# A change to a kernel

A Trainium2 kernel in raw Bass. Each change is traced through the code before it is run; then its result is given, and at the end why.

## The inputs

From the reference program:

~~~python
D_MODEL = 1024
BATCH = 1
SEQ = 512
DEPTH = 2
GRID_W = 64
CTX_LEN = 256
EXPAND = 2
D_INNER = EXPAND * D_MODEL
HG_HEAD_DIM = 128
HG_HEADS = D_INNER // HG_HEAD_DIM
HG_STREAMS = 5
FT_GROUPS = 8
FT_GROUP_DIM = D_INNER // FT_GROUPS
CHUNK = 64
N_MIXERS = 2
N_HGRN = (DEPTH + 1) // 2
N_FOURIER = DEPTH // 2
EPS = 1e-6
DEPTH_2 = 1
N_META = 16
D_RNN = 1024
N_RNN_HEADS = 4
RNN_HEAD_DIM = D_RNN // N_RNN_HEADS
RNN_CONV_WIDTH = 4
RG_LRU_C = 8.0
D_CONV = 1024
CONV_WIDTH = 31
D_FF = 2816
FFN_RESIDUAL_WEIGHT = 0.5
IN_SIZES = (D_RNN, D_RNN, D_CONV, D_CONV, D_MODEL, D_MODEL)
IN_TOTAL = sum(IN_SIZES)
IN_SPLITS = tuple(int(v) for v in np.cumsum(IN_SIZES)[:-1])
_drawn_inputs = setup_inputs
def setup_inputs(seed=0):
    out = dict(first_inputs(seed))
    for name, value in second_inputs(seed + 1).items():
        if name != "x":
            out[name + "_2"] = value
    return out
def setup_inputs(seed=0):
    import zlib
    import numpy as np
    out = dict(_drawn_inputs(seed))
    spreads = {}
    factors = {'ctx': 7.924,
     'c_ctx': 8.0,
     'ada_b': 4.779,
     'norm_g': 3.14,
     'hg_lb_logits': 6.511,
     'hg_norm_g': 4.358,
     'ffn1_norm_2': 6.461,
     'mix_norm_2': 6.388,
     'b_in_2': 9.824,
     'rnn_conv_b_2': 12.127,
     'rg_b_a_2': 61.123,
     'rg_b_x_2': 49.451,
     'conv_dw_b_2': 64.0,
     'conv_ln_g_2': 61.368,
     'conv_ln_b_2': 200.0,
     'conv_b_proj_2': 200.0,
     'ffn2_norm_2': 21.987,
     'final_norm_2': 21.067}
    for name, (base, spread) in spreads.items():
        noise = np.random.default_rng([zlib.crc32(name.encode()), seed]).standard_normal(out[name].shape)
        drawn = base * np.exp(spread * noise) if base else spread * noise
        out[name] = __import__('jax').numpy.asarray(drawn.astype(out[name].dtype))
    for name, factor in factors.items():
        out[name] = (out[name] * factor).astype(out[name].dtype)
    return out
~~~

## The kernel

This version passes the check below. Parts that the changes do not touch are left out, as marked.

~~~python
from contextlib import ExitStack
import numpy as np
import concourse.bass as bass
from concourse import mybir
F32 = mybir.dt.float32
F32R = mybir.dt.float32r
I32 = mybir.dt.int32
ALU = mybir.AluOpType
ACT = mybir.ActivationFunctionType
ds = bass.ds
P = 128
D = 1024
KD = D // P
E = 2048
HEADS = E // P
T = 512
# ... lines 17 to 19 left out
TA = TC + T
AT = TA // P
GROUPS = 8
META = 16
TM = META + T
HALF = TM // 2
NW = TM + META
# ... lines 27 to 29 left out
IN_HALVES = ("f2c",)
# ... lines 31 to 33 left out
EARLY = 4
Z_BANK = 2
BLOCKS_TO_FT = HEADS * 6 + 2 * KD
BLOCKS_TO_OUT = BLOCKS_TO_FT + 4 * GROUPS
OUT_ORDER = [BLOCKS_TO_OUT + 2 * m + n for n in range(2) for m in range(EARLY)]
LATE = 2
EPS = 1e-6
LEVELS = 7
BLK = KD * P
BF = 258
# ... lines 44 to 49 stand in the diff
          ("b_in", 48), ("rw", RW * KD), ("rb", KD), ("b_a", KD), ("b_x", KD), ("lam", KD),
          ("dw", DW * KD), ("dwb", KD), ("ln_g", KD), ("ln_b", KD), ("cpb", KD), ("ffn2_g", KD),
          ("out_g", KD)]
VEC = {}
_at = 0
# ... lines 55 to 69 left out
    def wait(self, lag=0):
        self.eng.wait_ge(self.sem, self.i * self.per + self.base + self.n - lag)
    def link(self, instruction):
        self.mark(instruction)
        self.wait()
    def enter(self, i, per):
        self.base += self.n
        self.n, self.i, self.per = 0, i, per
    def leave(self, trips):
        assert self.n == self.per, f"{self.sem.name}: {self.n} signals an iteration, not {self.per}"
        self.base += trips * self.per
        self.n, self.i, self.per = 0, 0, 0
class Region:
    def __init__(self, nc, start):
        self.nc, self.at, self.start = nc, start, start
    def take(self, name, shape, dt=F32):
        size = int(np.prod(shape[1:])) * 4
        tensor = self.nc.alloc_sbuf_tensor_at(name, shape, dt, offset=self.at)
        self.at += (size + 31) // 32 * 32
        return tensor
# ... lines 90 to 102 left out
def halves(ap):
    return ap.rearrange("p (a b) -> p a b", a=2)
def program(nc, wts, ada_in, gate_in, x_in, ctx_in, meta_in, vec_in, mask_in, ident_in, dft_in, chan_in, out):
    nblocks = wts.shape[0]
    with ExitStack() as top:
# ... lines 108 to 114 left out
        ones_d = g.take("ones_d", [P, P])
        ones_h = g.take("ones_h", [P, P], F32R)
        ident = g.take("ident", [P, P])
        eps = g.take("eps", [P, 1])
        zero = g.take("zero", [P, 1])
# ... lines 120 to 125 stand in the diff
        scale = g.take("scale", [P, 3, KD])
        csil = g.take("csil", [P, KD, 2])
        lbt = g.take("lbt", [P, 6, 2 * HEADS])
        rgc = g.take("rgc", [P, 8, KD])
# ... lines 130 to 170 left out
        x1 = f.take("x1", [P, KD, T])
        n1 = {k: f.take(f"n1_{k}", [P, 2 if k == "tmp" else 1, T]) for k in ("sum", "sq", "tmp")}
# ... lines 173 to 194 left out
        n2 = {k: b.take(f"n2_{k}", [P, 2 if k == "tmp" else 1, TM]) for k in ("sum", "sq", "tmp")}
        n_start = b.at
        n_hi, n_lo = b.take("n_hi", [P, KD, NW], F32R), b.take("n_lo", [P, KD, NW], F32R)
        assert b.at <= r.at
        m = g.over()
        m.at = n_start
# ... lines 201 to 224 left out
        ps = top.enter_context(nc.psum_tensor("ps", [P, 8, T], F32))
# ... lines 226 to 254 left out
        osq_cut = sem("osq_cut")
        z_taken = sem("z_taken")
        kept_s, early_done = sem("kept_hi_done"), sem("early_done")
        def residual_sems(tag):
# ... lines 259 to 267 stand in the diff
        h_folded, z_out, cos_done = sem("h_folded"), sem("z_out"), sem("cos_done")
        p_hi_done, p_split = sem("p_hi_done"), sem("p_split")
        pe_ft, act_ft, dve_ft = sem("pe_ft"), sem("act_ft"), sem("dve_ft")
        dft_split = {e: sem(f"dft_split_{e}") for e in ("act", "dve")}
        ffn = {}
        for f_ in ("f1", "f2"):
            sems = {k: sem(f"{f_}_{k}") for k in ("scaled", "gate", "up", "product", "hi", "lo")}
            ffn |= {f"{f_}{c}": (sems, n_ * 8) for n_, c in enumerate("abc")}
        RP = {t: {"res": sem(f"{t}_res")} for t in ("f1a", "f1b", "f2a", "f2b")}
        half_done = {t: sem(f"{t}_half_done") for t in IN_HALVES}
        mx_acc, mx_act, mx_dve = sem("mx_acc"), sem("mx_act"), sem("mx_dve")
        ln_pe, ln_act, ln_dve, ln_sum = sem("ln_pe"), sem("ln_act"), sem("ln_dve"), sem("ln_sum")
        ln_norm, ln_silu, ln_hi, ln_lo = [sem(f"ln_{n}") for n in ("norm", "silu", "hi", "lo")]
        YA = {"res": sem("projection_read")}
        mg_sum, mg_hi_s, mg_lo_s = sem("mg_sum"), sem("mg_hi_done"), sem("mg_lo_done")
        PE_U, ACT_U, DVE_U = 2 * KD, 2 * KD, 2 * KD + 1
        nf_hi, nf_lo = y_lo[:, 0:KD], y_lo[:, KD:2 * KD]
        def col(name, j, n=1):
            return vec[:, ds(VEC[name] + j, n)]
        def row(t, j):
            return t[:, j] if isinstance(j, int) else t[:, ds(j, 1)].rearrange("p a n -> p (a n)")
        def tree(l):
            if l == 0:
                return f_st[:]
            at = TA - (TA >> (l - 1))
# ... lines 293 to 299 left out
        def hinted(eng, first, end):
            return nc.Fori(first, end, engines=[eng.engine], hint_back_edge=True)
# ... lines 302 to 304 left out
            def enter(self, i, per):
                self.i, self.per = i, per
            def leave(self, trips):
                self.base += trips * self.per
                self.i = self.per = 0
# ... lines 310 to 316 left out
        def _(sp):
            sp.dma_start(vec[:], vec_in).then_inc(vec_in_s, 16)
            for n, (dst, a, b_) in enumerate(ADA_LOADS):
                sp.dma_start(dst, ada_in[a:b_].rearrange("b p n -> p b n")).then_inc(ada_loaded[n], 16)
# ... lines 321 to 339 left out
            done = BLOCKS_TO_OUT + len(OUT_ORDER)
# ... lines 341 to 352 left out
        def _(pool):
# ... lines 354 to 378 left out
            pool.dma_start(x1[:], x_in).then_inc(x1_in_s, 16)
# ... lines 380 to 385 left out
        def _(pe):
# ... lines 387 to 393 left out
            def take(k):
                s, use = st.slot(k)
                pe.wait_ge(lo_ready[s], use + 2)
                return s
# ... lines 398 to 403 left out
            def whole(hi, lo, a=0, b=T):
                return lambda k: ([hi[:, k, a:b]], [lo[:, k, a:b]])
            def halved(hi, lo):
                return lambda k: ([hi[:, k, 0:HALF], hi[:, k, HALF:TM]],
                                  [lo[:, k, 0:HALF], lo[:, k, HALF:TM]])
            def bank2(b):
                return [ps[:, b, 0:HALF], ps[:, b + 1, 0:HALF]]
            def mean(N, n, src, added=None, bank=6):
                if added:
                    pe.wait_ge(added["add"], KD + 1)
                else:
                    pe.wait_ge(N["sum"], 1)
                if n == TM:
                    for q in range(2):
                        last = nc.tensor.matmul(ps[:, 6 + q, 0:HALF], ones_d[:], src[:, q * HALF:(q + 1) * HALF],
                                                start=True, stop=True)
# ... lines 420 to 425 stand in the diff
            pe.sem_inc(w_used[1], 1)
            pe.sem_inc(gate_used, 1)
            pe.wait_ge(consts_set, 1)
            pe.wait_ge(small["act"], 1)
            for n, (raw_, a, b_) in enumerate(ADA_LOADS):
                pe.wait_ge(ada_loaded[n], 16)
                for k in range(KD):
                    if n == 1 and k == KD - 2:
                        mean(N0, T, st_sum[:, 0])
# ... lines 435 to 437 left out
                if n == 1:
                    mean(N0C, TC, st_sum[:, 1], bank=5)
# ... lines 440 to 445 left out
            pe.wait_ge(N0C["root"], 1)
            def tile(t):
                return slice(t * P, (t + 1) * P)
            def as_cut(N, xs, earlier=0):
                def of(k):
                    pe.wait_ge(N["lo"], k + 1 + earlier)
# ... lines 452 to 454 left out
            def begin_output():
# ... lines 456 to 461 left out
                at, half = k // EARLY * KD, (KD - (LATE if k >= EARLY else 0)) // 2
# ... lines 463 to 474 left out
            def pe_head(i, j):
# ... lines 476 to 528 left out
                def diagonal():
# ... lines 530 to 537 left out
                def level(l):
# ... lines 539 to 551 left out
                    for t in range(TT):
                        cs, n = (half_tiles(t), HALF_TILE) if l == LEVELS - 1 else (quarter_tiles(t), QUARTER)
                        for x, keys in enumerate(cs):
                            at = cs[x ^ 1] if l >= LEVELS - 2 else keys
# ... lines 556 to 625 left out
            pe.wait_ge(kept_s, EARLY)
# ... lines 627 to 634 left out
            def residual(R, trips, nb, xs, n, nk=KD, done=0):
                with hinted(pe, 0, trips) as i:
                    st.enter(i, 2 * nb)
                    for a in range(2):
                        o = bank2(2 * a) if n == TM else [ps[:, 2 * a]]
                        for q in range(nb):
                            s = take(a * nb + q)
                            if q == 0:
                                pe.wait_ge(R["res"], i * 2 + (done + a + 1))
                            tiles(s, o, xs, range(q * KD, q * KD + nk), q == 0, q == nb - 1
                                  ).then_inc(w_used[s], 1)
                st.leave(trips)
            for i in range((KD - EARLY) // 2):
                st.enter(0, 4)
                for a in range(2):
                    for q in range(2):
                        s = take(a * 2 + q)
                        if q == 0:
                            pe.wait_ge(RC["res"], (3, 5, 7, 8)[i * 2 + a])
# ... lines 654 to 660 stand in the diff
                tiles(s, [ps[:, k]], whole(nf_hi, nf_lo), range(KD), True, True).then_inc(w_used[s], 1)
            def turn(c):
                pe.wait_ge(h_folded, c + 1)
                for t in range(TT):
                    last = nc.tensor.transpose(ps[:, 4, tile(t)], h_fold[:, tile(t)], ident[:])
                last.then_inc(pe_ft, 1)
            def over_tokens(c):
                pe.wait_ge(dft_split["dve"], 1)
                pe.wait_ge(dve_ft, c * 2 + 2)
                for t in range(TT):
                    part, m_ = divmod(t, FOLD)
                    o, at = ((ps[:, 6, 0:BF], slice(0, BF)), (ps[:, 7, 0:HALF_T], slice(HALF_T, T)))[part]
                    last = three([o], t_hi[:, tile(t)], t_lo[:, tile(t)],
                                 [F_hi[:, m_, at]], [F_lo[:, m_, at]], m_ == 0, m_ == FOLD - 1)
# ... lines 675 to 678 left out
            for n in range(KD + second):
                if n < KD:
                    done = tiles(s0, [ps[:, 0]], xs, [n], n == 0, n == KD - 1, n)
                    if n == KD - 1:
                        done.then_inc(w_used[s0], 1)
                if n >= second:
# ... lines 685 to 687 left out
                    done = tiles(s1, [ps[:, 1]], xs, [k], k == 0, k == KD - 1, k)
            done.then_inc(w_used[s1], 1)
# ... lines 690 to 760 left out
            def mean_of_half(N, n, half):
                c = n // 2
                pe.wait_ge(N["sum"], half + 1)
                nc.tensor.matmul(ps[:, 6 + half, 0:c], ones_d[:], n2["sum"][:, 0, half * c:(half + 1) * c],
                                 start=True, stop=True).then_inc(N["mean"], 1)
# ... lines 766 to 768 left out
            def last_rows(R, N, done, h_, n, count):
                st.enter(0, 2)
                s = []
                for half in range(2):
                    xs = half_of(*h_, half, n)
                    for a in range(2):
                        if half == 0:
                            s.append(take(a))
                            pe.wait_ge(R["res"], KD - 2 + a + 1)
                        last = tiles(s[a], [ps[:, 2 * a + half, 0:n // 2]], xs, range(count), True, True)
                        last.then_inc(w_used[s[a]] if half else done, 1)
# ... lines 780 to 782 left out
            def feed_forward(tags, before_, N, last_tag, n, x_, h_, late_mean, N_next):
# ... lines 784 to 791 left out
                def one(S, i, before, xs):
                    st.enter(i, 2)
                    for k, reader in ((0, "scaled"), (1, "up")):
                        s = take(k)
                        pe.wait_ge(before_R["res"], KD + 1 + k)
                        pe.wait_ge(S[reader], i + (before + 1))
                        o = bank2(2 * k) if halves_ else [ps[:, 2 * k]]
                        tiles(s, o, inner if k else xs, range(KD), True, True).then_inc(w_used[s], 1)
                before_R = before_
                for tag, count in zip(tags, FF_GROUPS):
                    S, before = ffn[tag]
                    early = 0 if before else 1
                    if early:
                        one(S, 0, 0, first)
                        if halves_:
                            pe.wait_ge(RF["add"], KD + 1)
                            nc.tensor.matmul(ps[:, 4], ones_d[:], n1["sum"][:, 0], start=True, stop=True
                                             ).then_inc(NFIN["mean"], 1)
                        st.leave(1)
                    with hinted(pe, 0, count - early) as i:
                        one(S, i, before + early, inner)
# ... lines 813 to 815 left out
                    if tag in half_done:
                        residual(R, KD // 2 - 1, 1, as_cut(S, hs, before + 1), n, count)
                        last_rows(R, N_next, half_done[tag], h_, n, count)
                        continue
                    residual(R, KD // 2, 1, as_cut(S, hs, before + 1), n, count)
                    pe.wait_ge(R["res"], KD + (2 if tag == tags[-1] else 1))
# ... lines 822 to 828 stand in the diff
                    s = take(k)
                    if k in WIDE:
                        p_ = WIDE.index(k)
                        pe.wait_ge(mx_acc, i * 14 + 3 + (WIDE[p_ - 2] if p_ > 1 else WIDE[p_ - 2] - 14))
                        xs = halved(n_hi, n_lo) if k < 6 else whole(n_hi, n_lo, META, TM)
                        o = bank2(2 * (p_ % 2)) if k < 6 else [ps[:, 2 * (p_ % 2)]]
                        tiles(s, o, xs if k else as_cut(NMIX, xs), range(KD), True, True).then_inc(w_used[s], 1)
# ... lines 836 to 848 left out
            def rnn_out(ks, aside=None):
                st.enter(0, len(ks))
                for n, k in enumerate(ks):
                    if k < 4:
                        pe.wait_ge(mx_acc, KD // 2 * 14 + min(2, k + 1))
                    else:
                        pe.wait_ge(YA["res"], 2 + k - 3)
# ... lines 856 to 864 left out
            def ln_mean(bank, n, src):
                pe.wait_ge(ln_sum, n)
                nc.tensor.matmul(ps[:, bank], ones_d[:], src, start=True, stop=True).then_inc(ln_pe, 1)
# ... lines 868 to 873 left out
            pe.wait_ge(YA["res"], 7)
            xs, second = as_cut({"lo": ln_lo}, whole(v_hi, v_lo)), KD // 2
            s0 = take(0)
            for n in range(KD + second):
                if n < KD:
                    done = tiles(s0, [ps[:, 0]], xs, [n], n == 0, n == KD - 1, n)
                    if n == KD - 1:
                        done.then_inc(w_used[s0], 1)
                if n >= second:
                    k = n - second
                    if k == 0:
                        pe.wait_ge(YA["res"], 8)
                        s1 = take(1)
                    done = tiles(s1, [ps[:, 2]], xs, [k], k == 0, k == KD - 1, k)
            done.then_inc(w_used[s1], 1)
# ... lines 889 to 892 left out
            for a in range(2):
                pe.wait_ge(YA["res"], 2 * KD + 1 + a)
# ... lines 895 to 902 left out
        def _(act):
# ... lines 904 to 906 left out
            def cut(k, n=BLK):
# ... lines 908 to 910 left out
                run(w_hi[:, s, 0:n], w_raw[:, s, 0:n], ACT.Copy).then_inc(hi_ready[s], 1)
            def after(k, n=BLK):
                st.wait_done(act, k)
                cut(k + 2, n)
            def fetch_root():
                run(unused[:], eps[:], ACT.Sqrt)
# ... lines 917 to 922 stand in the diff
                    run(hi(k), tmp(k), ACT.Identity, bias=shift(k)).then_inc(N["hi"], 1)
            def squares(R, src, sq):
                for k in range(KD):
                    if k > 1:
                        act.wait_ge(R["add"], k - 1)
                    run(sq(k), src(k), ACT.Square).then_inc(R["sq"], 1)
            def square_one(R, m_, src, sq, credit):
                act.wait_ge(R["res"], m_ + (1 + credit))
                act.wait_ge(R["add"], m_ + 2)
                run(sq, src, ACT.Square).then_inc(R["sq"], 1)
# ... lines 933 to 944 left out
            def copy_ada(n):
                act.wait_ge(ada_part, n + 1)
                run(ada_row[:, n], ps[0:2, n], ACT.Copy).then_inc(ada_copied, 1)
# ... lines 948 to 957 left out
            def first_hi(N, hi, src, n):
                for k in range(KD):
                    act.wait_ge(N["tmp"], k + 1)
                    run(hi(k), src(k), ACT.Identity, bias=ada0[:, k, n:n + 1], scale=scale[:, n, k:k + 1]
                        ).then_inc(N["hi"], 1)
# ... lines 963 to 965 left out
            def act_head(i, j, f):
# ... lines 967 to 970 left out
                def early_after(k):
# ... lines 972 to 974 left out
                    if EARLY <= k + 2 < 2 * EARLY:
                        s, use = st.slot(k + 2)
                        act.wait_ge(w_loaded[s], use * 16 + 16)
                        run(kept_hi[:, k + 2 - EARLY], w_raw[:, s, BLK - LATE * P:BLK], ACT.Copy).then_inc(kept_s, 1)
# ... lines 979 to 1031 left out
                def weave_queries(l):
# ... lines 1033 to 1039 left out
                    run(kept_queries(l)[:], woven(Q, 0, T, 2 ** l, 1), ACT.Copy).then_inc(q_woven, 1)
# ... lines 1041 to 1045 left out
                def root_of_output(of):
                    if of is not None:
                        act.wait_ge(pe_scan, of * PE_SCAN + 18)
                        run(rt[:], ps[:, 5], ACT.Sqrt, bias=eps[:]).then_inc(act_scan, 1)
                def cut_output():
                    if f is not None:
                        act.wait_ge(y_ready, f + 1)
                        run(row(y_hi, f), ytmp[:], ACT.Copy).then_inc(y_hi_ready, 1)
# ... lines 1054 to 1097 left out
            with hinted(act, 0, HEADS - 2) as f:
                st.enter(f, 6)
                act_head(f + 2, f + 1, f)
            st.leave(HEADS - 2)
            st.enter(0, 2 * EARLY)
# ... lines 1103 to 1119 stand in the diff
                    st.leave(trips)
                else:
                    with hinted(act, 0, trips - 1) as i:
                        st.enter(i, 2 * nb)
                        one(i)
                    st.leave(trips - 1)
                    one_last = trips - 1
                    for a in range(2):
                        if sums:
# ... lines 1129 to 1138 stand in the diff
                run(row(z_rows, i * 2 + k), ps[:, k], ACT.Silu).then_inc(z_out, 1)
            def turned_hi(c):
                act.wait_ge(pe_ft, c * 2 + 1)
                run(t_hi[:], ps[:, 4], ACT.Copy).then_inc(act_ft, 1)
            def frequencies_hi(c):
                act.wait_ge(pe_ft, c * 2 + 2)
                run(row(g_hi, c)[:, HALF_T + 1:T], ps[:, 7, 1:HALF_T], ACT.Copy)
                act.wait_ge(cos_done, c + 1)
                run(row(g_hi, c)[:, 0:HALF_T + 1], p_cos[:], ACT.Copy).then_inc(act_ft, 1)
# ... lines 1148 to 1150 left out
            run(F_hi[:], F_raw[:], ACT.Copy).then_inc(dft_split["act"], 1)
            gate_row(0, 1)
            act.wait_ge(chan_in_s, 16)
            run(C_hi[:], C_raw[:], ACT.Copy).then_inc(dft_split["act"], 1)
# ... lines 1155 to 1170 left out
            def act_group(i, j):
                def spectrum_hi(a):
# ... lines 1173 to 1177 left out
                    run(p_hi[:, a], ps[:, a], ACT.Copy).then_inc(p_hi_done, 1)
                def odd_part(m_):
                    if j is not None:
                        act.wait_ge(pe_ft, j * 2 + (PE_U + 1 + m_))
                        run(o_sb[:, m_], ps[:, 5 + 2 * m_, 0:256], ACT.Copy).then_inc(act_ft, 1)
                def output_hi(m_):
                    if j is not None:
                        act.wait_ge(dve_ft, j * 4 + (DVE_U + 1 + 2 * m_))
                        run(row(y_hi, j * 2 + m_), yg[:], ACT.Copy).then_inc(act_ft, 1)
# ... lines 1187 to 1207 left out
            def raw_residual(R, N, blocks, src, hi, gain, sq):
                st.enter(0, sum(blocks))
                done = 0
                for m_, nb in enumerate(blocks):
                    for k in range(done, done + nb):
                        after(k)
                    done += nb
                    act.wait_ge(R["res"], m_ + 3)
                    run(hi(m_), src(m_), ACT.Identity, bias=zero[:], scale=gain(m_)).then_inc(N["hi"], 1)
                    act.wait_ge(R["add"], m_ + 1)
                    run(sq, src(m_), ACT.Square).then_inc(R["sq"], 1)
                st.leave(1)
            act.wait_ge(meta_scaled, 1)
            run(xg_hi[:, :, 0:META], meta_g[:], ACT.Copy).then_inc(meta_hi, 1)
            raw_residual(RF, NF1, (1,) * EARLY + (2,) * (KD - EARLY), lambda m_: row(x1, m_),
                         lambda m_: row(xg_hi, m_)[:, META:TM],
                         lambda m_: fgain[:, ds(m_, 1)], n1["sq"][:, 0])
            fetch_root()
# ... lines 1226 to 1233 stand in the diff
                def one(S, j, before, passed):
                    i = j + passed
                    st.enter(j, 2)
                    after(0)
                    act.wait_ge(S["scaled"], i + (before + 2))
                    run(gated[:, 0:n], gated[:, 0:n], ACT.Silu).then_inc(S["gate"], 1)
                    after(1)
                    act.wait_ge(S["product"], i + (before + 1))
                    run(row(hi, i), product[:, 0:n], ACT.Copy).then_inc(S["hi"], 1)
                for tag, count in zip(tags, FF_GROUPS):
                    S, before = ffn[tag]
                    early = 0 if before else 1
                    if early:
                        one(S, 0, 0, 0)
                        st.leave(1)
                        aside()
                    with hinted(act, 0, count - early) as i:
                        one(S, i, before, early)
                    st.leave(count - early)
# ... lines 1253 to 1259 stand in the diff
                act.wait_ge(R["add"], KD)
                run((n2["sq"], n2["tmp"])[a][:, 0, half * c:(half + 1) * c],
                    hb[:, m_, TM - n + half * c:TM - n + (half + 1) * c], ACT.Square).then_inc(R["sq"], 1)
            def half_root(N, n, half):
                c = n // 2
                act.wait_ge(N["mean"], half + 1)
                run(n2["sq"][:, 0, half * c:(half + 1) * c], ps[:, 6 + half, 0:c], ACT.Sqrt, bias=eps[:]
                    ).then_inc(N["root"], 1)
            feed_forward(("f1a", "f1b", "f1c"), RD1, TM, False, sg1, hid1, hid1_hi,
                         lambda: root(NFIN, ps[:, 4], n1["sq"][:, 0]))
            block_norm(NMIX)
            with hinted(act, 0, KD // 2) as i:
                st.enter(i, 14)
                own.enter(i, 4)
                def out_of(k, dst, func, bias):
                    n = TM if k < 6 else T
                    b0 = 2 * (WIDE.index(k) % 2)
                    acc = ps[:, b0:b0 + 2, 0:HALF] if n == TM else ps[:, b0]
                    run(halves(dst) if n == TM else dst, acc, func, bias=bias).then_inc(mx_acc, 1)
                def heads_out(dst, bias):
                    for a in range(2):
                        last = run(halves(dst[:, a]), ps[:, 4 + 2 * a:6 + 2 * a, 0:HALF], ACT.Sigmoid,
                                   bias=col(bias, i * 2 + a))
# ... lines 1283 to 1297 left out
                for a in range(2):
                    dve(2 + a)
                    run(xr_hi[:, a], xr[:, a], ACT.Copy).then_inc(mx_act, 1)
# ... lines 1301 to 1319 left out
                for a in range(2):
                    dve(7 + a)
                    run(pp[:, a], pp[:, a], ACT.Sqrt, bias=tiny[:]).then_inc(mx_act, 1)
# ... lines 1323 to 1346 left out
            run(n2["sq"][:, 0, 0:T], ps[:, 7], ACT.Sqrt, bias=eps[:]).then_inc(ln_act, 1)
            run(warm[:], zero[:], ACT.Silu)
            st.enter(0, 2)
            for k in range(KD):
# ... lines 1351 to 1353 left out
                run(cv[:, k], cv[:, k], ACT.Silu, bias=col("ln_b", k)).then_inc(ln_silu, 1)
                act.wait_ge(ln_silu, k + 1)
                run(v_hi[:, k], cv[:, k], ACT.Copy).then_inc(ln_hi, 1)
            st.leave(1)
            with hinted(act, 0, KD // 2) as i:
                st.enter(i, 2)
                for a in range(2):
                    after(a)
                    act.wait_ge(mg_sum, i * 2 + (a + 1))
                    run(row(mg_hi, i * 2 + a), mt[:, a], ACT.Copy).then_inc(mg_hi_s, 1)
# ... lines 1364 to 1377 left out
        def _(dve):
# ... lines 1379 to 1381 left out
            tt, ts, stt = v.tensor_tensor, v.tensor_scalar, v.scalar_tensor_tensor
# ... lines 1383 to 1387 left out
            def after(k, n=BLK):
                cut(k + 2, n)
            def sum_squares(R, n, acc, sq):
                for k in range(n):
                    dve.wait_ge(R["sq"], k + 1)
                    if k:
                        dve.wait_ge(R["add"], k)
# ... lines 1395 to 1408 stand in the diff
                            ).then_inc(N["lo"], 1)
            def open_sums(R, acc, sq):
                v.memset(acc, 0.0).then_inc(R["add"], 1)
                v.memset(sq, 0.0).then_inc(R["sq"], 1)
            def add_square(R, m_, acc, sq):
# ... lines 1414 to 1423 stand in the diff
                dve.sem_inc(R["res"], 2)
            dve.sem_inc(dve_ft, 1)
            dve.sem_inc(YA["res"], 2)
            for tag in ("f1a", "f2a"):
                dve.sem_inc(ffn[tag][0]["scaled"], 1)
                dve.sem_inc(ffn[tag][0]["up"], 1)
                dve.sem_inc(ffn[tag][0]["lo"], 1)
            v.memset(ones_d[:], 1.0 / D)
            v.memset(ones_h[:].bitcast(F32), 1.0 / P)
            v.memset(eps[:], EPS)
# ... lines 1434 to 1440 left out
            tt(lbt[:, 1:3], lb, lbt[:, 0:1].broadcast_to([P, 2, 2 * HEADS]), ALU.subtract).then_inc(consts_set, 1)
# ... lines 1442 to 1465 left out
            dve.sem_inc(N0["sum"], 1)
            sum_squares(R0C, KD, st_sum[:, 1, 0:TC], lambda k: st_tmpc[:, k % 2])
            dve.wait_ge(R0C["add"], KD)
            dve.sem_inc(N0C["sum"], 1)
            def over_root(N, x, rt_):
                dve.wait_ge(N["root"], 1)
                own.link(v.reciprocal(rt_, rt_))
                for k in range(KD):
                    tt(x[:, k], x[:, k], rt_, ALU.mult).then_inc(N["tmp"], 1)
# ... lines 1475 to 1500 left out
            def dve_head(i, j, f):
# ... lines 1502 to 1517 left out
                def modulation():
# ... lines 1519 to 1524 left out
                    for n in range(KD):
                        for a, raw in enumerate((gate_raw[:], w_raw[:, s])):
                            src = raw[:, n * P:(n + 1) * P]
# ... lines 1528 to 1595 left out
                def passed(g_):
# ... lines 1597 to 1600 left out
                    acc = ps[:, 4 + g_ % 2].rearrange("p (x c) -> p x c", c=P)
# ... lines 1602 to 1691 left out
            sums = (n1["sum"][:, 0], n1["sq"][:, 0])
# ... lines 1693 to 1695 left out
            def early_row(k):
                dve.wait_ge(early_done, k + 1)
                stt(x1[:, k], ps[:, k], gates[:, k, 0:1], x1[:, k], ALU.mult, ALU.add).then_inc(RC["res"], 1)
# ... lines 1699 to 1706 left out
            def residual(R, trips, nb, out_row, factor, n, sums, N=None, ahead=True, done=0):
                if sums and not done:
                    open_sums(R, *sums)
                def one(i, cuts, last=False):
                    for a in range(2):
                        m_ = i * 2 + (a + done)
                        for q in range(nb - 1):
                            if cuts:
                                after(a * nb + q)
                        if sums:
                            add_square(R, m_, *sums)
                        st.wait_done(dve, a * nb + nb - 1)
                        r_ = out_row(m_)
# ... lines 1720 to 1728 stand in the diff
                with hinted(dve, 0, n_loop) as i:
                    st.enter(i, 2 * nb)
                    one(i, True)
                st.leave(n_loop)
# ... lines 1733 to 1746 stand in the diff
                c = c + later
                of_c = (lambda t: t[:, c:c + 1]) if isinstance(c, int) else (lambda t: t[:, ds(c, 1)])
                shift = ada1[:, c, 0:1] if isinstance(c, int) else row(ada1, c)[:, 0:1]
                gain = of_c(scale[:, 2])
                own.link(stt(h_now[:], row(x1, c), gain, n1["sq"][:, 0], ALU.mult, ALU.mult))
                up, down = h_now[:, 1:HALF_T], h_now[:, T - 1:HALF_T:-1]
                stt(h_fold[:, 1:HALF_T], up, of_c(shift2), down, ALU.add, ALU.add)
                tt(h_fold[:, HALF_T + 1:T], up, down, ALU.subtract)
                ts(h_fold[:, 0:T:HALF_T], h_now[:, 0:T:HALF_T], shift, None, ALU.add)
                ts(of_c(h_mid), h_now[:, HALF_T:HALF_T + 1], shift, None, ALU.add).then_inc(h_folded, 1)
# ... lines 1757 to 1759 left out
            def cosines(c):
                mid = h_mid[:, c:c + 1] if isinstance(c, int) else h_mid[:, ds(c, 1)]
                dve.wait_ge(pe_ft, c * 2 + 2)
                stt(p_cos[:], middle[:], mid, ps[:, 6, 0:HALF_T + 1], ALU.mult, ALU.add).then_inc(cos_done, 1)
            def frequencies_lo(c):
                dve.wait_ge(act_ft, c * 2 + 2)
                hi, lo = row(g_hi, c).bitcast(F32), row(g_lo, c)
                tt(lo[:, HALF_T + 1:T], ps[:, 7, 1:HALF_T], hi[:, HALF_T + 1:T], ALU.subtract)
                tt(lo[:, 0:HALF_T + 1], p_cos[:], hi[:, 0:HALF_T + 1], ALU.subtract).then_inc(dve_ft, 1)
# ... lines 1769 to 1847 left out
            def raw_residual(R, N, blocks, bank, src, factor, gain, hi, lo, add):
                st.enter(0, sum(blocks))
                done = 0
                for m_, nb in enumerate(blocks):
# ... lines 1852 to 1854 left out
                    st.wait_done(dve, done - 1)
                    stt(src(m_), ps[:, bank(m_)], factor(m_), src(m_), ALU.mult, ALU.add).then_inc(R["res"], 1)
                    after(done - 1)
                    dve.wait_ge(N["hi"], m_ + 1)
                    stt(lo(m_), src(m_), gain(m_), hi(m_).bitcast(F32), ALU.mult, ALU.subtract).then_inc(N["lo"], 1)
# ... lines 1860 to 1863 left out
            def spread(a, n):
# ... lines 1865 to 1868 left out
            tt(meta_g[:], meta[:], spread("ffn1_g", META), ALU.mult).then_inc(meta_scaled, 1)
# ... lines 1870 to 1882 left out
            def add_both(m_):
                tt(n1["sum"][:, 0], n1["sum"][:, 0], n1["sq"][:, 0], ALU.add)
                return stt(both_sum[:, META:TM], n1["sq"][:, 0], fgain_sq[:, ds(m_, 1)], both_sum[:, META:TM],
                           ALU.mult, ALU.add)
            raw_residual(RF, NF1, (1,) * EARLY + (2,) * (KD - EARLY),
                         lambda m_: m_ if m_ < EARLY else 2 * (m_ % 2), lambda m_: row(x1, m_),
                         lambda m_: row(gates, m_ + KD)[:, 0:1],
# ... lines 1890 to 1898 stand in the diff
                    i = j + passed
                    acc = [ps[:, 2 * k:2 * k + 2, 0:HALF] if n == TM else ps[:, 2 * k] for k in range(2)]
                    g_, p_, r_ = [halves(t_[:]) if n == TM else t_[:, 0:n] for t_ in (gated, product, rate_)]
                    st.enter(j, 2)
                    st.wait_done(dve, 0)
                    tt(g_, acc[0], r_, ALU.mult).then_inc(S["scaled"], 1)
                    after(0)
                    aside()
                    st.wait_done(dve, 1)
                    dve.wait_ge(S["lo"], i + (before + 1))
                    tt(p_, acc[1], r_, ALU.mult).then_inc(S["up"], 1)
                    dve.wait_ge(S["gate"], i + (before + 1))
                    dve.wait_ge(S["up"], i + (before + 2))
                    tt(product[:, 0:n], product[:, 0:n], gated[:, 0:n], ALU.mult).then_inc(S["product"], 1)
                    after(1)
                    dve.wait_ge(S["hi"], i + (before + 1))
                    tt(row(lo, i), product[:, 0:n], row(hi, i).bitcast(F32),
                       ALU.subtract).then_inc(S["lo"], 1)
                for tag, count in zip(tags, FF_GROUPS):
# ... lines 1918 to 1925 left out
                    final = tag == tags[-1]
                    sums = (n2["sum"][:, 0, 0:n], n2["sq"][:, 0, 0:n]) if final else None
# ... lines 1928 to 1930 left out
            def half_row(R, n, a, half, tag):
# ... lines 1932 to 1934 left out
                else:
                    dve.wait_ge(half_done[tag], a + 1)
                x = hb[:, m_, TM - n + half * c:TM - n + (half + 1) * c]
                stt(x, ps[:, 2 * a + half, 0:c], 0.5, x, ALU.mult, ALU.add).then_inc(R["res"], 1)
            def half_sum(R, N, n, a, half):
# ... lines 1940 to 1942 left out
                acc = n2["sum"][:, 0, c]
                tt(acc, acc, (n2["sq"], n2["tmp"])[a][:, 0, c], ALU.add).then_inc(N["sum"] if a else R["add"], 1)
            def half_inverse(N, n, half):
                c = slice(half * (n // 2), (half + 1) * (n // 2))
                dve.wait_ge(N["root"], half + 1)
                own.link(v.reciprocal(n2["sq"][:, 0, c], n2["sq"][:, 0, c]))
            def invert_final():
                dve.wait_ge(NFIN["root"], 1)
# ... lines 1951 to 1959 left out
            dve.wait_ge(NF1["root"], 1)
# ... lines 1961 to 1968 left out
            with hinted(dve, 0, KD // 2) as i:
# ... lines 1970 to 1977 left out
                def tap(a, t):
                    dst = (row(cv, i * 2 + a), odd_taps)[t % 2]
                    src = vpad[:, META + t:META + t + T]
# ... lines 1981 to 1989 left out
                    if t == DW - 1:
                        own.wait()
                        dst = row(cv, i * 2 + a)
# ... lines 1993 to 2009 left out
                for t in range(RW):
                    for a in range(2):
                        src = xpad[:, a, t:t + TM]
# ... lines 2013 to 2070 left out
            total, other = centred_sq[:, KD - 1], centred_sq[:, KD - 2]
# ... lines 2072 to 2078 left out
            for k in (4, 5, 6, 7):
                own.wait(1)
                dst = (total, other)[k % 2]
# ... lines 2082 to 2094 left out
            total, other = centred_sq[:, 0], centred_sq[:, 1]
            for k in range(2, KD):
# ... lines 2097 to 2101 left out
                dst = (total, other)[k % 2]
# ... lines 2103 to 2139 left out
            total, square = n2["sum"][:, 0, 0:T], n2["sq"][:, 0, 0:T]
# ... lines 2141 to 2173 left out
def _blocks(w, ks=None):
# ... lines 2175 to 2177 left out
    groups, at = [], 0
# ... lines 2179 to 2185 left out
def _stream(i):
# ... lines 2187 to 2201 left out
    def feed_forward(name):
        gu, down = _blocks(i[name + "_w_gu_2"][0])[0], _blocks(i[name + "_w_down_2"][0], FF_GROUPS)
        blocks, at = [], 0
# ... lines 2205 to 2255 left out
    return masks, np.eye(P, dtype=np.float32), np.ascontiguousarray(seq), np.ascontiguousarray(chan)
def kernel(**inputs):
# ... lines 2258 to 2261 left out
    masks, ident, seq, chan = _tables()
# ... lines 2263 to 2273 left out
~~~

## The check

Each version is built for the chip and then run in the instruction-level simulator with its race detector on. The run must end, and the outputs must be finite and agree with the reference within bounds. A version can fail by a data race, a semaphore race, a deadlock, NaN or inf, wrong values, a read of memory that it has not written, or a refusal by the build. The simulator fills memory that was never written with NaN and refuses most reads of bytes that still belong to an earlier tile. The race detector takes semaphore waits and drains, with what follows from them, as order. Queue order serves between TensorE's matmuls and transposes, except in the row-tile case below; on another engine it does not order a compute instruction's write after an earlier compute instruction's read, whatever the distance. It also counts as data races, when nothing orders them, two engines on one PSUM bank and 32-partition quadrant, reads included; two matmuls from different row tiles of one tiling mode into one bank and quadrant; and two Pool instructions in which different Q7 cores both read or both write the same 16 partitions, the cores being counted from each operand's start partition. A wait on an engine's compute instruction covers its earlier compute instructions. Most reads of SBUF or PSUM bytes last written under another tensor's name are refused, padding included.

## Change 1, to the kernel above

~~~diff
--- before.py
+++ after.py
@@ -44,6 +44,8 @@
 HALF_T = T // 2
 FOLD = TT // 2
 HALF_TILE = P // 2
+NORM_TILE = {T: P, TM: TM // 6}
+TOKEN_BANKS = (4, 5, 6, 7, 0, 1)
 QUARTER = P // 4
 _sizes = [("c", 2 * KD), ("ada_b0", 16), ("gate_b", 16), ("ada_b1", 16), ("norm_g0", KD), ("norm_g1", KD),
           ("lb", 2 * 2 * HEADS), ("hg_g", 1), ("final_g", KD), ("ffn1_g", KD), ("mix_g", KD),
@@ -120,6 +122,7 @@
         tiny = g.take("tiny", [P, 1])
         eps_sq = g.take("eps_sq", [P, 1])
         unused, warm = g.take("unused", [P, 1]), g.take("warm", [P, 1])
+        by_token = g.take("by_token", [P, 8])
         ada0 = g.take("ada0", [P, 16, 2])
         ada1 = g.take("ada1", [P, 16, 2])
         gates = g.take("gates", [P, 16, 2])
@@ -259,9 +262,10 @@
             return {k: sem(f"{tag}_{k}") for k in ("res", "sq", "add")}
         def norm_sems(tag, *steps):
             return {k: sem(f"{tag}_{k}") for k in steps}
-        N0, N0C, N1, NMIX = [norm_sems(t, "sum", "mean", "root", "tmp", "hi", "lo") for t in ("n0", "n0c", "n1", "nmix")]
+        N0, N0C = [norm_sems(t, "sum", "mean", "root", "tmp", "hi", "lo") for t in ("n0", "n0c")]
+        N1, NMIX = [norm_sems(t, "mean", "root", "turned", "spread", "tmp", "hi", "lo") for t in ("n1", "nmix")]
         NFIN, NOUT = norm_sems("nfin", "mean", "root", "hi", "lo"), norm_sems("nout", "sum", "mean", "root", "lo")
-        NF1, NF2 = [norm_sems(t, "sum", "mean", "root", "hi", "lo") for t in ("nf1", "nf2")]
+        NF1, NF2 = [norm_sems(t, "mean", "root", "hi", "lo") for t in ("nf1", "nf2")]
         R0, R0C, RC, RF, RD1, RM, RD2 = [
             residual_sems(t) for t in ("r0", "r0c", "rc", "rf", "rd1", "rm", "rd2")]
         meta_scaled, meta_hi = sem("meta_scaled"), sem("meta_hi")
@@ -420,6 +424,21 @@
                 else:
                     last = nc.tensor.matmul(ps[:, bank, 0:n], ones_d[:], src[:, 0:n], start=True, stop=True)
                 last.then_inc(N["mean"], 1)
+            def norm_by_token(N, R, n, total, square, spread):
+                w = NORM_TILE[n]
+                at = [slice(t * w, (t + 1) * w) for t in range(n // w)]
+                pe.wait_ge(R["add"], KD + 1)
+                pe.wait_ge(R["res"], KD + 1)
+                for b_, c in zip(TOKEN_BANKS, at):
+                    nc.tensor.matmul(ps[0:w, b_, 0:2], total[:, c], ones_d[:, 0:2], start=True, stop=False)
+                pe.wait_ge(R["sq"], KD + 1)
+                for b_, c in zip(TOKEN_BANKS, at):
+                    last = nc.tensor.matmul(ps[0:w, b_, 0:2], square[:, c], ones_d[:, 0:2], start=False, stop=True)
+                last.then_inc(N["mean"], 1)
+                pe.wait_ge(N["turned"], 1)
+                for dst, diagonal in spread:
+                    last = nc.tensor.matmul(dst, ones_d[0:w], diagonal, start=True, stop=True)
+                last.then_inc(N["spread"], 1)
             def tile_cols(t):
                 return slice(t * P, (t + 1) * P)
             pe.sem_inc(w_used[0], 1)
@@ -654,7 +673,7 @@
                         tiles(s, [ps[:, 2 * a]], whole(y_hi, y_lo), range(q * KD, (q + 1) * KD), q == 0, q == 1
                               ).then_inc(w_used[s], 1)
                 st.leave(1)
-            mean(N1, T, n1["sum"][:, 0])
+            norm_by_token(N1, RC, T, n1["sum"][:, 0], n1["sq"][:, 0], [(ps[:, 7], n1["tmp"][:, 1])])
             def gates_of(i, k):
                 s = take(k)
                 pe.wait_ge(z_out, i * 2 + (k + 1))
@@ -822,7 +841,8 @@
                     before_R = R
             feed_forward(("f1a", "f1b", "f1c"), RF, NF1, RD1, TM, (xg_hi, xg_lo), (hid1_hi, hid1_lo),
                          lambda: mean(NF1, TM, both_sum, RF), NMIX)
-            mean(NMIX, TM, n2["sum"][:, 0])
+            norm_by_token(NMIX, RD1, TM, n2["sum"][:, 0], n2["sq"][:, 0],
+                          [(ps[:, 6 + q, 0:HALF], n2["tmp"][0:NORM_TILE[TM], 1, q * HALF:(q + 1) * HALF]) for q in range(2)])
             with hinted(pe, 0, KD // 2) as i:
                 st.enter(i, 14)
                 for k in range(14):
@@ -917,6 +937,13 @@
             def root(N, acc, rt_, floor=eps[:]):
                 act.wait_ge(N["mean"], 1)
                 run(rt_, acc, ACT.Sqrt, bias=floor).then_inc(N["root"], 1)
+            def root_by_token(N, n):
+                w = NORM_TILE[n]
+                act.wait_ge(N["mean"], 1)
+                r_ = by_token[0:w].unsqueeze(2)
+                if n == TM:
+                    run(r_[:, 4:6], ps[0:w, 0:2, 0:1], ACT.Sqrt, bias=eps[0:w])
+                run(r_[:, 0:4], ps[0:w, 4:8, 0:1], ACT.Sqrt, bias=eps[0:w]).then_inc(N["root"], 1)
             def norm_hi(N, hi, tmp, shift):
                 for k in range(KD):
                     act.wait_ge(N["tmp"], k + 1)
@@ -1103,17 +1130,25 @@
             act_head(None, HEADS - 1, HEADS - 2)
             st.leave(1)
             act_head(None, None, HEADS - 1)
-            def residual(R, trips, nb, src, sq, sums, ahead=True, done=0, square_first=True):
-                def one(i):
+            def residual(R, trips, nb, src, sq, sums, ahead=True, done=0, square_first=True, closing=False):
+                def one(i, last=False):
                     for a in range(2):
                         m_ = i * 2 + (a + done)
                         for q in range(nb):
                             if sums and square_first and q == nb - 1:
                                 square_one(R, m_, src(m_), sq, 2)
-                            after(a * nb + q)
+                            if not (last and a and q == nb - 1):
+                                after(a * nb + q)
                         if sums and not square_first:
                             square_one(R, m_, src(m_), sq, 2)
-                if ahead:
+                if closing:
+                    with hinted(act, 0, trips - 1) as i:
+                        st.enter(i, 2 * nb)
+                        one(i)
+                    st.leave(trips - 1)
+                    st.enter(0, 2 * nb)
+                    one(trips - 1, True)
+                elif ahead:
                     with hinted(act, 0, trips) as i:
                         st.enter(i, 2 * nb)
                         one(i)
@@ -1129,10 +1164,13 @@
                             square_one(R, one_last * 2 + a, src(one_last * 2 + a), sq, 2)
             for k in range(EARLY):
                 square_one(RC, k, x1[:, k], n1["sq"][:, 0], 2)
-            residual(RC, (KD - EARLY) // 2, 2, lambda m_: row(x1, m_), n1["sq"][:, 0], True, done=EARLY)
+            residual(RC, (KD - EARLY) // 2, 2, lambda m_: row(x1, m_), n1["sq"][:, 0], True, done=EARLY, closing=True)
             fetch_root()
-            act.wait_ge(N1["sum"], 1)
-            root(N1, ps[:, 6], n1["sq"][:, 0])
+            root_by_token(N1, T)
+            after(3)
+            st.leave(1)
+            act.wait_ge(N1["spread"], 1)
+            run(n1["sq"][:, 0], ps[:, 7], ACT.Copy)
             norm_hi(N1, lambda k: nf_hi[:, k], lambda k: n1["tmp"][:, k % 2], lambda k: ada1[:, k, 0:1])
             def gate_row(i, k):
                 after(k)
@@ -1226,8 +1264,9 @@
             root(NF1, ps[:, 6:8, 0:HALF], halves(rate1[:]), eps_sq[:])
             def block_norm(N):
                 fetch_root()
-                act.wait_ge(N["sum"], 1)
-                root(N, ps[:, 6:8, 0:HALF], halves(n2["sq"][:, 0]))
+                root_by_token(N, TM)
+                after(1)
+                st.leave(1)
                 norm_hi(N, lambda k: n_hi[:, k, 0:TM], lambda k: n2["tmp"][:, k % 2], lambda k: zero[:])
             def feed_forward(tags, last_R, n, last, gated, product, hi, aside):
                 c0 = TM - n
@@ -1253,7 +1292,8 @@
                     final = tag == tags[-1]
                     residual(last_R if final else RP[tag], KD // 2 - (tag in half_done), 1,
                              lambda m_: row(hb, m_)[:, c0:TM], n2["sq"][:, 0, 0:n], final,
-                             not (final and last) or tag in half_done, square_first=tag not in half_done)
+                             not (final and last) or tag in half_done, square_first=tag not in half_done,
+                             closing=final and not last)
             def half_square(R, n, a, half):
                 c, m_ = n // 2, KD - 2 + a
                 act.wait_ge(R["res"], 2 + m_ + 2 * half + 1)
@@ -1395,14 +1435,21 @@
                         tt(acc, acc, sq(k), ALU.add).then_inc(R["add"], 1)
                     else:
                         v.tensor_copy(acc, sq(k)).then_inc(R["add"], 1)
-            def norm_apply(N, src, gain, shift, tmp, rt_, hi, lo):
+            def turn_by_token(N, n, diagonal):
+                w = NORM_TILE[n]
+                r_ = by_token[0:w, 0:n // w]
                 dve.wait_ge(N["root"], 1)
-                own.link(v.reciprocal(rt_, rt_))
+                own.link(v.reciprocal(r_, r_))
+                stt(diagonal[0:w].rearrange("p (t c) -> p t c", c=w),
+                    ident[0:w, 0:w].unsqueeze(1).broadcast_to([w, n // w, w]), float(D),
+                    r_.unsqueeze(2).broadcast_to([w, n // w, w]), ALU.mult, ALU.mult).then_inc(N["turned"], 1)
+            def norm_apply(N, src, gain, shift, tmp, rt_, hi, lo, view=lambda t: t):
+                dve.wait_ge(N["spread"], 1)
                 for k in range(KD + 1):
                     if k < KD:
                         if k > 1:
                             dve.wait_ge(N["lo"], k - 1)
-                        stt(tmp(k), src(k), gain(k), rt_, ALU.mult, ALU.mult).then_inc(N["tmp"], 1)
+                        stt(view(tmp(k)), view(src(k)), gain(k), rt_, ALU.mult, ALU.mult).then_inc(N["tmp"], 1)
                     if k:
                         dve.wait_ge(N["hi"], k)
                         stt(lo(k - 1), tmp(k - 1), shift(k - 1), hi(k - 1).bitcast(F32), ALU.add, ALU.subtract
@@ -1414,10 +1461,6 @@
                 dve.wait_ge(R["sq"], m_ + 1)
                 dve.wait_ge(R["add"], m_ + 1)
                 tt(acc, acc, sq, ALU.add).then_inc(R["add"], 1)
-            def close_sums(R, N, acc, sq):
-                dve.wait_ge(R["sq"], KD + 1)
-                dve.wait_ge(R["add"], KD + 1)
-                tt(acc, acc, sq, ALU.add).then_inc(N["sum"], 1)
             for s in range(2):
                 dve.sem_inc(lo_ready[s], 1)
             for R in (RC, RF, RM, RD1, RD2, *RP.values()):
@@ -1720,9 +1763,7 @@
                         acc = ps[:, 2 * a:2 * a + 2, 0:HALF] if n == TM else ps[:, 2 * a]
                         r_ = halves(r_) if n == TM else r_
                         stt(r_, acc, factor(m_), r_, ALU.mult, ALU.add).then_inc(R["res"], 1)
-                        if last and a:
-                            close_sums(R, N, *sums)
-                        if cuts:
+                        if cuts and not (last and a):
                             after(a * nb + nb - 1)
                 closing = bool(sums and N)
                 n_loop = trips - 1 if closing or not ahead else trips
@@ -1733,14 +1774,18 @@
                 if n_loop < trips:
                     st.enter(0, 2 * nb)
                     one(trips - 1, ahead, closing)
-                    st.leave(1)
+                    if not closing:
+                        st.leave(1)
             residual(RC, (KD - EARLY) // 2, 2, lambda m_: row(x1, m_), lambda m_: row(gates, m_)[:, 0:1], T,
                      sums, N1, done=EARLY)
+            turn_by_token(N1, T, n1["tmp"][:, 1])
+            after(3)
+            st.leave(1)
             own.link(stt(scale[:, 2], ada1[:, 8:16, 0:1].rearrange("p k n -> p (k n)"), 1.0,
                          vec[:, VEC["norm_g1"]:VEC["norm_g1"] + KD], ALU.add, ALU.mult))
             own.mark(ts(shift2[:], ada1[:, 0:8, 0:1].rearrange("p k n -> p (k n)"), 2.0, None, ALU.mult))
             norm_apply(N1, lambda k: x1[:, k], lambda k: scale[:, 2, k:k + 1], lambda k: ada1[:, k, 0:1],
-                       lambda k: n1["tmp"][:, k % 2], n1["sq"][:, 0], lambda k: nf_hi[:, k], lambda k: nf_lo[:, k])
+                       lambda k: n1["tmp"][:, k % 2], ps[:, 7], lambda k: nf_hi[:, k], lambda k: nf_lo[:, k])
             def fold(c, later=0):
                 if later:
                     dve.wait_ge(pe_ft, c * 2 + 1)
@@ -1890,9 +1935,12 @@
                          lambda m_: fgain[:, ds(m_, 1)], lambda m_: row(xg_hi, m_)[:, META:TM],
                          lambda m_: row(xg_lo, m_)[:, META:TM], add_both)
             def block_norm(N, name):
+                turn_by_token(N, TM, n2["tmp"][:, 1])
+                after(1)
+                st.leave(1)
                 norm_apply(N, lambda k: hb[:, k], lambda k: col(name, k), lambda k: zero[:],
-                           lambda k: n2["tmp"][:, k % 2], n2["sq"][:, 0], lambda k: n_hi[:, k, 0:TM],
-                           lambda k: n_lo[:, k, 0:TM])
+                           lambda k: n2["tmp"][:, k % 2], ps[:, 6:8, 0:HALF], lambda k: n_hi[:, k, 0:TM],
+                           lambda k: n_lo[:, k, 0:TM], halves)
             def feed_forward(tags, last_R, N, n, last, rate_, gated, product, hi, lo, meanwhile):
                 c0 = TM - n
                 def one(S, j, before, aside, passed=0):
~~~

### Trace

1. The hunks, in order.
- Constants `NORM_TILE` (T=512 → 128, TM=528 → 88) and `TOKEN_BANKS` (4,5,6,7,0,1).
- New SBUF tensor `by_token` [P,8].
- N1 and NMIX lose "sum" and gain "turned" and "spread"; NF1 and NF2 lose "sum".
- PE `norm_by_token`: means into `ps[0:w, bank, 0:2]`, then a spread matmul into bank 7 (N1) or banks 6,7 (NMIX). It replaces both `mean` calls.
- ACT `root_by_token`: Sqrt from banks 4:8 (and 0:2) into `by_token`.
- ACT `residual(closing)`: last trip unrolled, last `after` deferred.
- ACT N1: `after(3)`, wait on "spread", Copy of `ps[:, 7]` into `n1["sq"]`.
- ACT `block_norm`: `root_by_token`, `after(1)`; `closing=final and not last`.
- DVE: `turn_by_token` writes `tmp[:, 1]`; `norm_apply` waits on "spread"; `close_sums` is removed; last `after` and `leave` are deferred; `rt_` becomes `ps[:, 7]` or `ps[:, 6:8, 0:HALF]`.

2. Shapes and arithmetic. For T there are four tiles of 128 in banks 4–7. For TM, 528/6 = 88 gives six tiles, 0–3 in banks 4–7 and 4–5 in banks 0,1, matching `r_[:, 0:4]` and `r_[:, 4:6]`. The product `total[:, c].T @ ones_d[:, 0:2]` is the mean per token. The spread gives Σp (1/D)·ident[p,c]·D·r[p,t] = r[c,t] at column t·w+c, the token's index. Each bank holds one group: `start=True`, then `start=False` on the same columns. No other start lands on that bank in between, so the sum is sound. Each DVE `stt` takes only one PSUM tensor input, which is legal.

3. Are the sums complete when PE reads them? `open_sums` puts "add" and "sq" at 1. `add_square(m_)` adds the previous square and raises "add" to m_+2, so after m_=7 it stands at 9 = KD+1, holding squares 0–6. `square_one(7)` waits res ≥ 10 and add ≥ 9, then raises "sq" to 9. PE waits for add ≥ 9 and sq ≥ 9, the same two waits that `close_sums` carried. The values read are whole.

4. Are the token banks free? "res" has a credit of 2, so res ≥ 9 means rows 0–6 have been read. For RD1, row 6 is a=0, banks 0,1, so the start matmuls into banks 0,1 follow DVE's read of them. Row 7 uses banks 2,3, which `TOKEN_BANKS` avoids. Banks 4–7 were last read earlier by DVE or ACT instructions. The waits on "res" cover the earlier DVE instructions. The "add" ≥ 9 wait follows DVE's wait on "sq" ≥ 8, which covers the earlier ACT instructions. The choice of banks holds.

5. The chain up to the spread. PE "mean" → ACT Sqrt reads banks 4:8, raises "root" → DVE reciprocal under `own.link`, then `stt` raises "turned" → PE writes bank 7. The PE write therefore follows ACT's read of that bank through root and turned. `by_token` is written by ACT under its own name before DVE reads columns 0:4 or 0:6. In the TM case the first Sqrt carries no increment, but the wait on the second covers it. `tmp[:, 1]` is overwritten by `norm_apply` at k=1 only after `dve.wait_ge(N["spread"], 1)`, which follows the PE read.

6. Deferred `after` calls. ACT N1 runs trips−1 = 1 loop trip, then `st.enter(0, 4)` and `one(1, True)`, skipping only `after(3)`, issued after the root. `st.wait_done(act, 3)` needs PE matmuls issued before `norm_by_token`, so it is met. PE's next `take` comes after "spread", which needs only root and turned, both issued ahead of the deferred cuts. No cycle forms. The NMIX case is alike with `after(1)`: ACT closes for f1c (final, not last), and DVE closes for `sums and N`. The DVE call in `feed_forward` is left out, so what it passes as N for f2c is not visible.

7. Who reads bank 7 after N1's spread? Two engines do.
- ACT: `act.wait_ge(N1["spread"], 1)` then `run(n1["sq"][:, 0], ps[:, 7], ACT.Copy)`, on all 128 partitions and 512 columns.
- DVE: `dve.wait_ge(N["spread"], 1)` then, at k=0, `stt(view(tmp(0)), view(src(0)), gain(0), rt_, ...)` with `rt_ = ps[:, 7]`.

Is there any order between them? Before the Copy, ACT waits on "mean", on `wait_done(3)`, on whatever `cut` waits for, and on "spread". The latest DVE instruction these reach is the "turned" `stt` or DVE's `after(3)`, both issued before `norm_apply`. ACT's wait on N1["tmp"] ≥ 1 sits in `norm_hi`, after the Copy, so it does not put the Copy behind the k=0 `stt`.

In the other direction, the Copy has no `then_inc`. DVE at k=0 waits only on "spread". At k=1 the `stt` is issued with no new wait, since `k > 1` is false, and only afterwards comes `dve.wait_ge(N["hi"], 1)`. That wait would cover the Copy, as hi(0) is a later ACT instruction, so k ≥ 2 is ordered. The k=0 and k=1 reads are not: DVE's `after(3)` waits can only reach ACT's `cut`, which precedes the Copy.

The Trainium skill, "PSUM — Partial Sum Buffer", states that two engines on one bank and quadrant collide, a ScalarE read against a VectorE read included. The check counts this as a data race. Both readers are released by the same increment, with no path from one to the other, so the pair is unordered on every schedule.

8. The Copy's other side. It overwrites `n1["sq"]` after PE's read of `square`, ordered by "spread". `fold` later reads `n1["sq"][:, 0]` after `norm_apply` has waited on "hi" ≥ 8, which covers the Copy. The SBUF side is clean; only the bank is shared.

9. Remaining places. In NMIX only DVE reads banks 6,7 after the spread, with no ACT Copy. PE's first block waits via `as_cut(NMIX, ...)` on "lo" up to 8, which follows the last `stt`; the non-WIDE writes into banks 4–7 are left out. After N1, `over_tokens` writes bank 7 behind `dve_ft` ≥ 2, raised after `norm_apply`. Whether `hb` or earlier names own the `n2["tmp"]` bytes is not shown, but `turn_by_token` writes rows 0:88 before the matmul reads those same rows. The space growth is 32 bytes. Any remaining use of NF1["sum"] or NF2["sum"] would lie in omitted lines; the printed call passes `RF` as `added`.

10. Weighing. The counts, shapes and waits of steps 2–6 and 8 close, and no build refusal shows in the printed lines. The fault in step 7 does not depend on timing and is met at N1, before any NMIX code: ACT's Copy and DVE's k=0 and k=1 `stt` both read PSUM bank 7 with nothing ordering them. The forecast is a data race reported as a PSUM bank conflict.

Verdict before the run: it fails with a data race (chance of passing: 6 in 100).

### Result

The version failed with a data race.

~~~text
PsumBankConflict: PSUM bank conflict (core 0): DVE READ(ps) and the earlier Activation READ(ps) both use PSUM bank 7, partitions 0-31, and nothing orders them: the earlier instruction is Activation instruction #634 and engine DVE is only synchronized with Activation instructions through #633.
Prior Instruction I-6135 : ACT Activation wait:S[n1_spread]>=1 out=[dt.float32@n1_sq_112_set:[[512, 128], [1, 512]]] in=[dt.float32@ps_set+3584:[[4096, 128], [1, 512]], 0, 1, 0] func=ActivationFunctionType.Copy 
Current Instruction I-8449 : DVE TensorScalarPtr wait:S[n1_spread]>=1 out=[dt.float32@n1_tmp_113_set:[[1024, 128], [1, 512]]] in=[dt.float32@x1_110_set:[[4096, 128], [1, 512]], dt.float32@scale_66_set+16:[[24, 128], [1, 1]], dt.float32@ps_set+3584:[[4096, 128], [1, 512]]] op0=AluOpType.mult reverse0=False op1=AluOpType.mult reverse1=False apply_transpose=False is_tensor_scalar_addr=False is_scalar_tensor_tensor=True is_tensor_tensor_scan=False negate_second_output=False  update:S[n1_tmp]++1
~~~

## Trying a fix

Step 7 found it: DVE's I-8449 and ACT's Copy I-6135 both wait only for `n1_spread` >= 1 and read bank 7. DVE is synchronized through Activation #633, the Copy is #634. The repair here makes DVE's first read wait for the Copy itself.

~~~diff
--- before.py
+++ after.py
@@ -1171,5 +1171,5 @@
             st.leave(1)
             act.wait_ge(N1["spread"], 1)
-            run(n1["sq"][:, 0], ps[:, 7], ACT.Copy)
+            run(n1["sq"][:, 0], ps[:, 7], ACT.Copy).then_inc(N1["root"], 1)
             norm_hi(N1, lambda k: nf_hi[:, k], lambda k: n1["tmp"][:, k % 2], lambda k: ada1[:, k, 0:1])
             def gate_row(i, k):
@@ -1785,4 +1785,5 @@
                          vec[:, VEC["norm_g1"]:VEC["norm_g1"] + KD], ALU.add, ALU.mult))
             own.mark(ts(shift2[:], ada1[:, 0:8, 0:1].rearrange("p k n -> p (k n)"), 2.0, None, ALU.mult))
+            dve.wait_ge(N1["root"], 2)
             norm_apply(N1, lambda k: x1[:, k], lambda k: scale[:, 2, k:k + 1], lambda k: ada1[:, k, 0:1],
                        lambda k: n1["tmp"][:, k % 2], ps[:, 7], lambda k: nf_hi[:, k], lambda k: nf_lo[:, k])
~~~

The Copy raises `N1["root"]` to 2, and DVE waits for 2 before its first read of bank 7, so every such read follows the Copy. The first increment, also from ACT, precedes the second, so the earlier wait for 1 stays safe. The Copy needs nothing from `norm_apply`, so no cycle forms. The remaining risk is a fault in the NMIX part or in left-out lines that this one hid; the printed NMIX code has only DVE reading banks 6 and 7 after the spread. Chance of passing: 85 in 100.

The patched version passed the check.

The run confirms that the Copy's increment of `N1["root"]` and DVE's wait for 2 put every DVE read of bank 7 in `norm_apply` behind the Copy; the patched version was not run on a chip. This cures the fault. It gives up starting DVE's first `stt` at "spread": that read now waits for ACT's Copy too. The two hunks were tested only together. The printed code shows no second place to mend.

## Why change 1 failed

The rule is in the message and in the Trainium skill, "PSUM — Partial Sum Buffer": two engines on one bank and quadrant at the same time collide, a ScalarE read against a VectorE read included. A semaphore that releases both readers orders neither against the other. Before the change there was no such pair: DVE took `rt_` from SBUF `n1["sq"]`.

By that page, overlapping reads on a chip raise `PSUM_COLLISION` (status 1004) and mostly return wrong data; not run for this kernel.

The trace in hindsight. Step 7 decided it: it named the k=0 `stt` as the first unordered reader, as in the message. Its claim that k=1 is also unordered holds in the code; the message stops at k=0. Steps 6 and 7 rested on left-out lines (`cut`, `wait_done`, the DVE call in `feed_forward`), steps 4 and 9 on unprinted users of banks 4–7. The message's synchronization count settles that no left-out wait reaches the Copy. The patched version differs from the failing one only in the order between N1's Copy and `norm_apply`, so the doubts about N for f2c, NMIX's banks and NF "sum" close for the simulator.

To carry over. When a change lets DVE take an operand straight from a PSUM bank and quadrant that another engine also reads or writes, check that one access is ordered after the other's completion, directly or through other waits. A shared wait on the matmul's semaphore gives no such order, and two reads can collide. If the copy is moved, recheck which wait covers the readers of its SBUF output. If it is given an increment of a semaphore already in use, recheck the other waits on that semaphore.
